# A change to a kernel

A Trainium2 kernel in raw Bass. Each change is traced through the code before it is run; then its result is given, and at the end why.

## The inputs

From the reference program:

~~~python
D_MODEL = 2048
BATCH = 1
SEQ = 1024
DEPTH = 1
DEC_BATCH = 8
DEC_SEQ = 4
PAST_LEN = 8192
PAGE_SIZE = 128
ML_H = 4
ML_W = D_MODEL // 2
ML_DH = ML_W // ML_H
SA_H = 4
SA_W = D_MODEL // 4
SA_DH = SA_W // SA_H
MEM_H = 4
MEM_W = D_MODEL // 4
MEM_DH = MEM_W // MEM_H
MIX_W = ML_W + SA_W + MEM_W
IDX_H = 8
IDX_D = 64
IDX_SCALE = (IDX_H * IDX_D) ** -0.5
TOPK_MAX = 256
N_MEM = 256
CHUNK = 64
Q_BLOCK = 128
ROPE_THETA = 10000.0
EPS = 1e-6
F32 = jnp.float32
IN_SPLITS = (
    ('ml_q', ML_W), ('ml_k', ML_W), ('ml_v', ML_W), ('ml_o', ML_W), ('ml_z', ML_W),
    ('ml_i', ML_H), ('ml_f', ML_H),
    ('sa_q', SA_W), ('sa_k', SA_W), ('sa_v', SA_W), ('sa_z', SA_W),
    ('idx_q', IDX_H * IDX_D), ('idx_k', IDX_D), ('idx_w', IDX_H),
    ('mem_q', MEM_W), ('mem_z', MEM_W),
)
IN_W = sum(w for _, w in IN_SPLITS)
kernel_name = 'hymba_mlstm_dsa_memory_decode_step'
_drawn_inputs = setup_inputs
def setup_inputs(seed: int = 0) -> dict:
    key = jax.random.key(seed)
    ks = jax.random.split(key, 24)
    n_pages = PAST_LEN // PAGE_SIZE
    n_used = DEC_BATCH * n_pages
    n_pool = n_used + (n_used + 3) // 4
    def nrm(k, shape, s=1.0):
        return s * jax.random.normal(k, shape, F32)
    page_table = jax.random.permutation(ks[10], n_pool)[:n_used].reshape(DEC_BATCH, n_pages).astype(jnp.int32)
    b_gates = jnp.concatenate([nrm(ks[14], (DEPTH, ML_H), 0.1), 3.0 + nrm(ks[15], (DEPTH, ML_H), 0.5)], axis=-1)
    return {
        'x_prompt': nrm(ks[0], (BATCH, SEQ, D_MODEL)),
        'x_sample': nrm(ks[1], (DEC_BATCH, DEC_SEQ, D_MODEL)),
        'state_mlstm_C': nrm(ks[2], (DEPTH, DEC_BATCH, ML_H, ML_DH, ML_DH), 0.05),
        'state_mlstm_n': nrm(ks[3], (DEPTH, DEC_BATCH, ML_H, ML_DH), 0.5),
        'state_mlstm_m': nrm(ks[4], (DEPTH, DEC_BATCH, ML_H)),
        'cache_k': nrm(ks[5], (DEPTH, n_pool, PAGE_SIZE, SA_H, SA_DH)),
        'cache_v': nrm(ks[6], (DEPTH, n_pool, PAGE_SIZE, SA_H, SA_DH)),
        'cache_kidx': nrm(ks[7], (DEPTH, n_pool, PAGE_SIZE, IDX_D)),
        'cache_mem_k': nrm(ks[8], (DEPTH, DEC_BATCH, N_MEM, MEM_H, MEM_DH)),
        'cache_mem_v': nrm(ks[9], (DEPTH, DEC_BATCH, N_MEM, MEM_H, MEM_DH)),
        'page_table': page_table,
        'mem_prompt': nrm(ks[11], (BATCH, N_MEM, D_MODEL)),
        'g_pre': 1.0 + nrm(ks[12], (DEPTH, D_MODEL), 0.05),
        'w_in': nrm(ks[13], (DEPTH, D_MODEL, IN_W), D_MODEL ** -0.5),
        'b_gates': b_gates,
        'g_head': 1.0 + nrm(ks[16], (DEPTH, ML_W), 0.05),
        'w_mem_k': nrm(ks[17], (DEPTH, D_MODEL, MEM_W), D_MODEL ** -0.5),
        'w_mem_v': nrm(ks[18], (DEPTH, D_MODEL, MEM_W), D_MODEL ** -0.5),
        'g_mem': 1.0 + nrm(ks[19], (DEPTH, D_MODEL), 0.05),
        'w_out': nrm(ks[20], (DEPTH, MIX_W, D_MODEL), MIX_W ** -0.5),
        'g_post': 1.0 + nrm(ks[21], (DEPTH, D_MODEL), 0.05),
    }
def setup_inputs(seed=0):
    import zlib
    import numpy as np
    out = dict(_drawn_inputs(seed))
    spreads = {}
    factors = {}
    for name, (base, spread) in spreads.items():
        noise = np.random.default_rng([zlib.crc32(name.encode()), seed]).standard_normal(out[name].shape)
        drawn = base * np.exp(spread * noise) if base else spread * noise
        out[name] = jnp.asarray(drawn.astype(out[name].dtype))
    for name, factor in factors.items():
        out[name] = (out[name] * factor).astype(out[name].dtype)
    return out
~~~

## The kernel

This version passes the check below. Parts that the changes do not touch are left out, as marked.

~~~python
import math
from contextlib import ExitStack
import numpy as np
import concourse.bass as bass
from concourse import mybir
F32 = mybir.dt.float32
I32 = mybir.dt.int32
U32 = mybir.dt.uint32
ALU = mybir.AluOpType
ACT = mybir.ActivationFunctionType
AX = mybir.AxisListType.X
P = 128
D = 2048
KT = D // P
SEQ = 1024
DEC_B, DEC_T = 8, 4
NS = DEC_B * DEC_T
TOK = SEQ + NS
QT = SEQ // P
ML_H, ML_D = 4, 256
ML_W = ML_H * ML_D
CHUNK = P
NCH = SEQ // CHUNK
H, DH = 4, 128
HW = H * DH
IDX_H, IDX_D = 8, 64
# ... lines 27 to 33 left out
C_I = 5 * ML_W
C_F = C_I + ML_H
C_SQ = C_F + ML_H
C_SK, C_SV, C_SZ, C_IQ = (C_SQ + HW * j for j in range(1, 5))
C_IK = C_IQ + IDX_H * IDX_D
C_IW = C_IK + IDX_D
C_MQ = C_IW + IDX_H
C_MZ = C_MQ + HW
IN_W = C_MZ + HW
A_BLOCKS, A_W = 8, (IN_W - C_I) // 8
B_BLOCKS, B_W = C_I // 512, 512
# ... lines 45 to 47 left out
class Order:
    def __init__(self, eng, sem, passed=None):
        self.passed = passed
        self.eng, self.sem, self.total, self.i, self.per = eng, sem, 0, None, 0
# ... lines 52 to 60 left out
    def step(self, ins):
        self(ins)
        self.then()
    def loop(self, n, per):
        with self.eng.Fori(0, n) as i:
            begin, self.i, self.per = self.total, i, per
            yield i
            assert self.total - begin == per, (self.total - begin, per)
            self.i = None
        self.total = begin + per * n
class Program:
# ... lines 72 to 90 left out
    def sems(self, name, n):
        return [self.sem(f"{name}{j}") for j in range(n)]
    def sb(self, name, shape, dt=F32, at=None):
        return (at or self.outer).enter_context(self.nc.sbuf_tensor(name, shape, dt))
    def ps(self, name, shape, at, dt=F32):
# ... lines 96 to 109 left out
def normalise(k):
# ... lines 111 to 117 left out
    with ExitStack() as st:
# ... lines 119 to 128 left out
        def rows(what):
            return NS if what == 2 else P
# ... lines 131 to 151 left out
        def _(act):
            for n, u, i, what in pairs(act, QT, *rest):
# ... lines 154 to 161 left out
                for b in range(2):
                    nc.scalar.activation(put(4 * b, 4 * b + 4), turn[4 * u + b][:, :, 0:r],
                                         ACT.Copy).then_inc(kept_a, 1)
# ... lines 165 to 174 left out
        def _(dve):
# ... lines 176 to 178 left out
            for n, u, i, what in pairs(dve, QT, *rest):
# ... lines 180 to 182 left out
                nc.vector.tensor_scalar(ms[0:r, u:u + 1], ss[0:r, u:u + 1], 1.0 / D, EPS, ALU.mult,
                                        ALU.add).then_inc(meaned, 1)
# ... lines 185 to 212 left out
N_TILES = QT + 1
P_BANKS = 6
# ... lines 215 to 220 stand in the diff
        self.copied = k.sem(f"bank_copied_{tag}")
        self.stored = k.sems(f"stored_{tag}", P_BANKS)
    def rows(self, t):
        return (t * P, P) if t < QT else (SEQ, NS)
    def load(self, sp, b, u):
        sp.wait_ge(self.free, b + 1)
        for part in range(2):
            sp.dma_start(self.k.w[:, u, 8 * part:8 * part + 8, 0:self.w],
                         self.k.w_in_v[:, 8 * part:8 * part + 8, bass.ds(b * self.w + self.c0, self.w)]
                         ).then_inc(self.loaded[u], 16)
    def store(self, sp, b, u, i):
        for t in range(N_TILES):
            r0, r = self.rows(t)
            m = N_TILES * u + t
            sp.wait_ge(self.copied, i * 2 * N_TILES + m + 1 + P_BANKS)
            sp.dma_start(self.k.proj[r0:r0 + r, bass.ds(b * self.w + self.c0, self.w)],
                         self.k.pout[0:r, m % P_BANKS, 0:self.w]).then_inc(self.stored[m % P_BANKS], 16)
    def sync(self, sp, before_last=lambda: None):
        self.load(sp, 0, 0)
        with sp.Fori(0, self.n // 2 - 1) as i:
# ... lines 241 to 246 left out
        before_last()
# ... lines 248 to 266 stand in the diff
        k = self.k
        per = 2 * N_TILES
        with pe.Fori(0, self.n // 2) as i:
            for u in range(2):
                pe.wait_ge(self.loaded[u], i * 32 + 32)
                for t in range(N_TILES):
                    r0, r = self.rows(t)
                    m = N_TILES * u + t
                    pe.wait_ge(self.copied, i * per + m + 1)
                    for c in range(KT):
                        last = k.nc.tensor.matmul(k.bank[m % P_BANKS][0:r, 0:self.w],
                                                  k.xT[:, c, r0:r0 + r], k.w[:, u, c, 0:self.w],
                                                  start=c == 0, stop=c == KT - 1)
                    last.then_inc(self.done, 1)
                pe.wait_ge(self.done, i * per + N_TILES * (u + 1))
                pe.sem_inc(self.free, 1)
class Gates:
    def __init__(self, k, st):
        S = k.sem
        T = lambda name, shape: k.sb("gate_" + name, shape, F32, at=st)
        self.k = k
        self.loaded, self.steps, self.acted, self.ready, self.order, self.stored = (
            S("gates_loaded"), S("gate_steps"), S("gate_act"), S("gate_rows_ready"), S("gate_order"), S("gates_stored"))
        self.tables = [T(n, [ML_H, TOK]) for n in ("i", "f", "lf", "b", "m", "t", "rst", "isf")]
        self.small = [T("bias", [ML_H, 2])] + [T(n, [ML_H, 16]) for n in ("m0", "mp", "mn", "bl", "dk")]
    def load(self, sp):
# ... lines 293 to 295 left out
        for c, dst in ((C_I, gi), (C_F, gf)):
            sp.dma_start(dst[:, :], k.proj[:, c:c + ML_H].rearrange("t h -> h t")).then_inc(g_in, 16)
# ... lines 298 to 301 left out
    def store(self, sp):
# ... lines 303 to 306 left out
        for j, x in enumerate((bb, lf, gf, t1, gi)):
            sp.dma_start(k.grows[j, :, :], x[:, :]).then_inc(self.stored, 16)
        sp.dma_start(k.gdecay[:, :], dk[:, :]).then_inc(self.stored, 16)
        sp.dma_start(outs["prompt_m"][:, :], mm[:, SEQ - 1:SEQ]).then_inc(self.stored, 16)
        sp.dma_start(outs["sample_m"].rearrange("b h -> h b"),
                     mm[:, SEQ:TOK].rearrange("p (c t) -> p c t", t=DEC_T)[:, :, DEC_T - 1]).then_inc(self.stored, 16)
    def scalar(self, act):
        nc, g_abs, g_act = self.k.nc, self.steps, self.acted
        gi, _, lf, _, mm, t1, _, _ = self.tables
        dk = self.small[5]
        act.wait_ge(g_abs, 1)
        nc.scalar.activation(t1[:], t1[:], ACT.Exp, scale=-1.0).then_inc(g_act, 1)
        act.wait_ge(g_abs, 2)
        nc.scalar.activation(t1[:], t1[:], ACT.Ln).then_inc(g_act, 1)
        act.wait_ge(g_abs, 3)
        nc.scalar.activation(lf[:], lf[:], ACT.Exp).then_inc(g_act, 1)
        nc.scalar.activation(gi[:], gi[:], ACT.Exp).then_inc(g_act, 1)
        nc.scalar.activation(t1[:], mm[:], ACT.Exp, scale=-1.0).then_inc(g_act, 1)
        nc.scalar.activation(dk[:], dk[:], ACT.Exp).then_inc(g_act, 1)
    def vector(self, dve):
        nc, g_abs, g_act, g_in, g_order = self.k.nc, self.steps, self.acted, self.loaded, self.ready
        order = Order(dve, self.order)
# ... lines 329 to 371 left out
def project_first(k):
    nc, ins, outs = k.nc, k.ins, k.outs
    pr = Projection(k, "a", A_BLOCKS, A_W, C_I)
# ... lines 375 to 377 left out
        k.bank = [k.ps(f"bank{j}", [P, 512], st) for j in range(P_BANKS)]
        mbank = [k.ps(f"mbank{j}", [P, 512], st) for j in range(2)]
        k.w = k.sb("w", [P, 2, KT, 512], at=st)
        k.pout = k.sb("pout", [P, P_BANKS, 512], at=st)
# ... lines 382 to 428 left out
def rotate(k):
    nc, ins, outs = k.nc, k.ins, k.outs
    n_in = 5
    loaded = k.sems("rot_loaded", 2)
# ... lines 433 to 435 left out
    stored, passed = k.sems("rot_stored", 2), k.sem("pe_wait_passed")
# ... lines 437 to 439 left out
    with ExitStack() as st:
# ... lines 441 to 448 left out
        tb = k.sb("rot_tb", [P, 4, IDX_H + 1, IDX_D // 2], at=st)
# ... lines 450 to 507 left out
        def _(pe):
# ... lines 509 to 511 left out
            for n, u, i, what in pairs(pe, QT, "sample"):
                r = tile(n, what)[1]
                for g in range(5):
# ... lines 515 to 529 left out
                    if g == 4:
                        pe.sem_inc(passed, 1)
# ... lines 532 to 538 left out
        def _(act):
            for u in range(2):
                act.sem_inc(stored[u], 64)
            slots = (T_MQ, T_Q, T_K, T_IQ, T_IK)
            for n, u, i, what in pairs(act, QT, "sample"):
                r0, r = tile(n, what)
                cols = bass.ds(r0, r) if what is None else slice(r0, r0 + r)
                act.wait_ge(stored[u], i * 64 + 64)
                for g, s in enumerate(slots):
                    act.wait_ge(k.group_turned, 5 * n + g + 1)
                    w, m = (4, P) if g < 4 else (1, IDX_D)
                    nc.scalar.activation(keep[0:m, u, s:s + w, 0:r], banks[g][0:m, 0:w, 0:r],
                                         ACT.Copy).then_inc(kept, 1)
                act.wait_ge(kept, 5 * n + 10)
                who = "prompt" if what is None else "sample"
                rows = cols if what is None else slice(0, NS)
                act.dma_start(outs[f"{who}_k"][rows, :], rqk[0:r, u, H:2 * H, :].rearrange("p h d -> p (h d)")
                              ).then_inc(stored[u], 16)
                act.dma_start(outs[f"{who}_kidx"][rows, :], rix[0:r, u, IDX_H, :]).then_inc(stored[u], 16)
                act.dma_start(k.headT[:, 0:T_IK, cols], keep[:, u, 0:T_IK, 0:r]).then_inc(stored[u], 16)
# ... lines 559 to 562 left out
                act.dma_start(k.headT[0:IDX_D, T_IK, cols], keep[0:IDX_D, u, T_IK, 0:r]).then_inc(stored[u], 16)
            act.wait_ge(stored[0], 64 * (QT // 2 + 2))
            act.wait_ge(stored[1], 64 * (QT // 2 + 1))
S_COLS = PAST // 4 + DEC_T
MID = -3.15e38
def select(k):
    nc, ins = k.nc, k.ins
    pr = Projection(k, "b", B_BLOCKS, B_W, 0)
    S = k.sem
# ... lines 572 to 576 left out
    ki_in, q_in, q_free = S("kiT_loaded"), k.sems("qiT_loaded", 2), S("qiT_free")
    dots, relus, accs, biased = S("dots_ready"), S("relu_ready"), S("score_summed"), S("score_biased")
    order_sem, dve_passed, pool_passed = S("select_dve_order"), S("dve_wait_passed"), S("pool_wait_passed")
    sel_ready, (sel_out,) = S("selection_ready"), k.queue_sems("selection_stored", 1)
# ... lines 581 to 586 stand in the diff
    with ExitStack() as st:
        bank = [k.ps(f"sbank{j}", [P, 512], st) for j in range(8)]
        k.bank = bank
        k.w = k.sb("w_b", [P, 2, KT, 512], at=st)
        k.pout = k.sb("pout_b", [P, P_BANKS, 512], at=st)
# ... lines 592 to 594 left out
        qiT = k.sb("qiT", [P, 2, 4, P], at=st)
        relu = k.sb("relu", [P, 4, 512], at=st)
# ... lines 597 to 642 left out
        def _(sp):
            sp.dma_start(pti[:], ins["page_table"].rearrange("(p b) j -> (b j) p", b=2)).then_inc(k.pti_in, 16)
            for s2 in range(2):
                rows = slice(64 * s2, 64 * s2 + 64)
# ... lines 647 to 683 left out
        def _(pool):
# ... lines 685 to 694 left out
            for g in range(4):
                rows = slice(NS * g, NS * g + NS)
# ... lines 697 to 734 left out
        def _(pe):
# ... lines 736 to 790 left out
            for m, mm, tile, u, f, i in items(pe):
                if f == 0:
                    pe.wait_ge(q_in[u], 16 if i is None else i * 16 + 32)
                for h in range(IDX_H):
                    rows = slice(64 * (h % 2), 64 * (h % 2) + 64)
# ... lines 796 to 805 left out
        def _(act):
            for n in range(UNITS):
# ... lines 808 to 810 left out
                nc.scalar.activation(ktT[:, n % 2, 0:4, :].rearrange("p a b -> p (a b)"), bank[4][:, :],
                                     ACT.Copy).then_inc(kt_a, 1)
# ... lines 813 to 821 left out
            nc.scalar.activation(relu[:, (n - 1) % 2, :], bank[6 + (n - 1) % 2][:, :], ACT.Relu).then_inc(relu_s, 1)
# ... lines 823 to 825 left out
            for m, mm, tile, u, f, i in items(act):
                for h in range(IDX_H):
# ... lines 828 to 834 stand in the diff
            order(nc.vector.memset(qz[:], 0.0))
# ... lines 836 to 839 left out
            for b in range(DEC_B):
                for s2 in range(2):
                    rows = slice(64 * s2, 64 * s2 + 64)
# ... lines 843 to 864 left out
            nc.vector.tensor_tensor(ss[:, S_COLS - DEC_T:], bank[7][:, 0:4], nbias[:], ALU.add).then_inc(s_copied, 1)
# ... lines 866 to 868 left out
            nc.vector.tensor_tensor(rid[:, 0:PAST // 4].rearrange("p (s j) -> p s j", j=N_PAGES),
                                    ptf[:].unsqueeze(1).to_broadcast([P, 32, N_PAGES]),
                                    sstep[:].unsqueeze(2).to_broadcast([P, 32, N_PAGES]),
                                    ALU.add).then_inc(rid_ready, 1)
            nc.vector.tensor_copy(rid[:, S_COLS - DEC_T:], newrid[:]).then_inc(rid_ready, 1)
            dve.sem_inc(accs, 4)
            for m, mm, tile, u, f, i in items(dve):
# ... lines 876 to 882 left out
                nc.vector.tensor_scalar(dst, kpos[:], qr, NEG, ALU.is_gt, ALU.mult).then_inc(biased, 1)
                dve.wait_ge(biased, m + 1)
                for h in range(IDX_H):
                    dve.wait_ge(relus, m * 8 + h + 5)
                    if h:
                        dve.wait_ge(accs, m * 8 + h + 4)
# ... lines 889 to 948 left out
SCALE = DH ** -0.5
class Attention:
    def __init__(self, k, sems, t0, tiles, width, slot_q, biased, col_z, col_out, before):
        self.k, self.s, self.t0, self.tiles, self.width = k, sems, t0, tiles, width
        self.slot_q, self.biased, self.cz, self.co = slot_q, biased, col_z, col_out
        self.tb = before
    def load(self, sp, t, u):
        k, s = self.k, self.s
        rows = bass.ds(t * P + self.t0 * P, P)
# ... lines 958 to 977 left out
    def tensor(self, pe):
        k, s, nc, w = self.k, self.s, self.k.nc, self.width
        kT, v = (k.kT, k.v) if self.biased else (k.mkT, k.mv)
        nb = (w + 511) // 512
        base = self.tb * H
        with pe.Fori(0, self.tiles // 2) as i:
            def dots(j):
                u, h = j // H, j % H
                if h == 0:
                    pe.wait_ge(s.loaded[u], i * 32 + (16 * self.tb + 32))
# ... lines 988 to 1001 left out
            def mix(j):
# ... lines 1003 to 1005 left out
                pe.wait_ge(s.o_free, i * 8 + (j + base + 1))
# ... lines 1007 to 1010 left out
                last.then_inc(s.mixed, 1)
# ... lines 1012 to 1019 left out
    def scalar(self, act):
        k, s, nc, w = self.k, self.s, self.k.nc, self.width
        base = self.tb * H
# ... lines 1023 to 1032 stand in the diff
                nc.scalar.activation(k.p[:, j % 2, 0:w], src, ACT.Exp, bias=k.nm[:, j % 2:j % 2 + 1],
                                     scale=1.0 if self.biased else SCALE,
                                     accum_out=k.rs[:, j % 2:j % 2 + 1]).then_inc(s.p_ready, 1)
            def keep(j):
                act.wait_ge(s.turned, i * 8 + (j + base + 1))
                act.wait_ge(s.mixed, i * 8 + (j + base + 1))
                c = min(w, 512)
                nc.scalar.activation(k.pT[:, j % 2, 0:c], k.bank[4][:, 0:c], ACT.Copy).then_inc(s.kept_a, 1)
            for j in range(2 * H + 1):
                if j < 2 * H:
                    weigh(j)
                if j:
                    keep(j - 1)
    def vector(self, dve, order):
# ... lines 1047 to 1053 stand in the diff
                dve.wait_ge(s.dotted, i * 8 + (j + base + 1))
                if self.biased:
                    if j % H == 0:
                        dve.wait_ge(s.bias_in[u], i * 16 + (8 * self.tb + 16))
                    for b in range(nb):
                        c = slice(512 * b, min(w, 512 * b + 512))
                        order(nc.vector.scalar_tensor_tensor(
                            k.lg[:, q, c], k.bank[2 * q + b][:, 0:c.stop - c.start], SCALE,
                            k.bias[:, u, c], ALU.mult, ALU.add))
# ... lines 1063 to 1070 left out
            def keep(j):
                q = j % 2
                dve.wait_ge(s.turned, i * 8 + (j + base + 1))
                if w > 512:
                    dve.wait_ge(s.mixed, i * 8 + (j + base + 1))
# ... lines 1076 to 1079 left out
                if not self.biased:
                    dve.sem_inc(s.read, 1)
                order.step(nc.vector.reciprocal(k.rr[:, q:q + 1], k.rs[:, q:q + 1]))
                dve.sem_inc(s.p_free, 1)
            def finish(j):
                u, h, q = j // H, j % H, j % 2
# ... lines 1086 to 1106 stand in the diff
                if j >= 2:
                    finish(j - 2)
# ... lines 1109 to 1112 left out
def attend(k):
    nc, ins, outs = k.nc, k.ins, k.outs
    S = k.sem
# ... lines 1116 to 1122 stand in the diff
    new_stored, small_in = S("new_kv_stored"), S("decode_small_loaded")
    mk_turned, mk_kept = S("memk_turned"), S("memk_kept")
    lk_ready, lk_turned, pd_max, pd_exp, pd_ready, pd_turned = (
        S("dec_logits"), S("dec_logits_turned"), S("dec_max"), S("dec_exp"), S("dec_p_ready"), S("dec_p_turned"))
    mkd_in, mkd_free, qz_ready = k.sems("dec_memk_loaded", 2), S("dec_memk_free"), S("dec_query_slot")
# ... lines 1128 to 1135 left out
    with ExitStack() as st:
        bank = k.bank = [k.ps(f"abank{j}", [P, 512], st) for j in range(8)]
        k.kT, k.v = k.sb("kT", [P, H, SEQ], at=st), k.sb("v", [P, QT, HW], at=st)
        k.mkT, k.mv = k.sb("mkT", [P, H, N_MEM], at=st), k.sb("mv", [P, 2, HW], at=st)
        k.qT, k.z = k.sb("qT", [P, 2, H, P], at=st), k.sb("z", [P, 2, HW], at=st)
# ... lines 1141 to 1147 stand in the diff
        mvd = vg[:, 0:N_C, :]
        lk, pdT, pmT = (k.sb(x, [P, 2, P], at=st) for x in ("lk", "pdT", "pmT"))
# ... lines 1150 to 1156 left out
        mqT, mkd = k.sb("mqT", [P, H, NS], at=st), k.sb("mkd", [P, 2, 2, HW], at=st)
# ... lines 1158 to 1166 left out
        def _(sp):
            for t in range(DEC_T):
                for dst, src in ((k.kn4, outs["sample_k"]), (k.vn4, outs["sample_v"])):
                    sp.dma_start(dst[t, :, :, :], src.rearrange("(b t) c -> b t c", t=DEC_T)[:, t:t + 1, :]
                                 .to_broadcast([DEC_B, DEC_T, HW])).then_inc(new_stored, 16)
# ... lines 1172 to 1194 left out
            for j, c in enumerate((C_SZ, C_MZ)):
                sp.dma_start(zd[:, j, :], k.proj[SEQ:TOK, c:c + HW]).then_inc(out_in, 16)
# ... lines 1197 to 1318 left out
        def _(dve):
# ... lines 1320 to 1365 left out
            for i in order.loop(N_C // 4, 4):
                for c in range(4):
                    dve.wait_ge(pz_used, i * 4 + (c + 1))
                    order.step(nc.vector.memset(pz[:, c, :], 0.0))
                    cols = bass.ds(i * 32 + 16 * (c // 2), 16)
                    nc.vector.tensor_copy(pz[:, c, cols], pmT[:, c % 2, cols]).then_inc(pz_ready, 1)
            def own_head(dst, src):
                order.step(nc.vector.tensor_scalar(dst[:], src[:, 0:DH], hm[:, 0:1], None, ALU.mult))
                for h in range(1, H):
                    order.step(nc.vector.scalar_tensor_tensor(dst[:], src[:, h * DH:(h + 1) * DH], hm[:, h:h + 1],
                                                              dst[:], ALU.mult, ALU.add))
            dve.wait_ge(closed, 1)
            own_head(oc, bank[6])
# ... lines 1379 to 1385 stand in the diff
            for i in order.loop(N_B // 4, 4):
                for c in range(4):
                    dve.wait_ge(pz_used, i * 4 + (N_C + c + 1))
                    order.step(nc.vector.memset(pz[:, c, :], 0.0))
# ... lines 1390 to 1393 left out
            for n in range(DEC_T):
                order.step(nc.vector.scalar_tensor_tensor(ob[:], vn[:, n, :], pd[:, TOPK + n:TOPK + n + 1], ob[:],
# ... lines 1396 to 1404 left out
def mlstm(k):
    nc, ins, outs = k.nc, k.ins, k.outs
    S = k.sem
    consts_in, filled, order_sem = S("mlstm_consts"), S("ones_and_zeros"), S("mlstm_dve_order")
    rows_in, cols_turned, cols_kept = S("gate_rows_loaded"), S("gate_cols_turned"), S("gate_cols_kept")
    loaded, a_stored = k.sems("chunk_loaded", 2), k.sems("a_stored", 2)
    turned, qk_kept, qs_ready = S("qk_turned"), S("qkT_kept"), S("scaled_q_ready")
    s_done, e_ready, dt_ready, sd_ready = S("qk_dots"), S("log_decay"), S("decay_ready"), S("weights_ready")
# ... lines 1413 to 1419 stand in the diff
    d_dots, d_dt, d_sd = S("dec_dots"), S("dec_decay"), S("dec_weights")
    st_in, st_stored = k.sems("state_loaded", 4), k.sems("state_stored", 4)
# ... lines 1422 to 1425 left out
    d_bank_free, wo_in, passed = S("dec_banks_free"), S("w_out_first_loaded"), S("wait_passed")
    K_SCALE = ML_D ** -0.5
    with ExitStack() as st:
        bank = [k.ps(f"mbank_{j}", [P, 512], st) for j in range(8)]
        T = lambda name, shape, dt=F32: k.sb("ml_" + name, shape, dt, at=st)
        rowb = T("rows_everywhere", [P, 2, ML_H, TOK])
        cols = T("cols", [P, NCH + 1, 3, ML_H])
        dkb = T("decay_everywhere", [P, ML_H, 16])
        cmask, gain = T("causal", [P, P]), T("gain", [P, ML_W])
        qin, kin, oin, zin = (T(n, [P, 2, ML_W]) for n in ("q", "k", "o", "z"))
        vin = T("v", [P, 2, ML_H, V1])
        state = T("state", [P, ML_H, 2, V1])
# ... lines 1438 to 1444 stand in the diff
        junk = T("junk", [P, ML_D])
        nrow = T("nrow", [2 * ML_H, P])
        ds = T("dec_states", [P, 4, 2, V1])
        dmask, drow = T("dec_mask", [NS, NS]), T("dec_row_of", [NS, DEC_B])
        dqT, dkT = T("dec_qT", [P, 8, NS]), T("dec_kT", [P, 8, NS])
        dq1, dk1 = T("dec_q_slot", [P, 2, 2, NS]), T("dec_k_slot", [NS, 2, ML_D])
        dkw = T("dec_kw", [NS, ML_W])
        nin, nT, nnT, nout = T("n_in", [NS, ML_D]), T("nT", [P, 2, NS]), T("nnT", [P, 2, NS]), T("n_out", [NS, ML_D])
        zero = T("zero", [P, NS])
        block = st.enter_context(nc.Block())
        @block.sync
        def _(sp):
# ... lines 1457 to 1463 left out
            sp.dma_start(gain[:, :], ins["g_head"][0:1, :].partition_broadcast(P)).then_inc(consts_in, 16)
            sp.dma_start(dmask[:, :], ins["dec_causal"][:, :]).then_inc(consts_in, 16)
            sp.dma_start(drow[:, :], ins["dec_row_of"][:, :]).then_inc(consts_in, 16)
            def load(rows, r, u, sem):
                for dst, c in ((qin, C_Q), (kin, C_K), (oin, C_O), (zin, C_Z)):
                    sp.dma_start(dst[0:r, u, :], k.proj[rows, c:c + ML_W]).then_inc(sem, 16)
# ... lines 1470 to 1478 left out
            def store(c, u):
                sp.wait_ge(a_ready, c * ML_H + (2 * ML_H + ML_H))
                sp.dma_start(k.hcat[bass.ds(c * P, P), 0:ML_W], a[:, u, :]).then_inc(a_stored[u], 16)
# ... lines 1482 to 1508 left out
            sp.wait_ge(a_ready, 8 + NCH * ML_H + ML_H)
            sp.dma_start(k.hcat[SEQ:TOK, 0:ML_W], a[0:NS, 0, :]).then_inc(d_out, 16)
# ... lines 1511 to 1515 left out
            for u in range(2):
                sp.wait_ge(a_stored[u], 16 * (NCH // 2 + 1))
        @block.vector
        def _(dve):
# ... lines 1520 to 1529 left out
            dve.wait_ge(cols_kept, 2)
# ... lines 1531 to 1544 stand in the diff
                                                          small[0:r, q, 0:1], ALU.max, ALU.max))
                nc.vector.reciprocal(small[0:r, q, 0:1], small[0:r, q, 0:1]).then_inc(rd_ready, 1)
            def output(n, q, r, psum, u, h):
                dve.wait_ge(rooted, n)
                order.step(nc.vector.tensor_tensor(small[0:r, q, 3:4], small[0:r, q, 3:4], small[0:r, q, 0:1], ALU.mult))
# ... lines 1550 to 1556 stand in the diff
                    dve.wait_ge(num_done, i * 8 + (j + 1))
                    nc.vector.tensor_tensor(
# ... lines 1559 to 1567 left out
                        ALU.mult, ALU.mult).then_inc(sd_ready, 1)
                def finish(j):
# ... lines 1570 to 1575 stand in the diff
                for j in range(2 * ML_H):
                    u, h, q = j // ML_H, j % ML_H, j % 2
                    if j + 1 < 2 * ML_H:
                        scaled_q(j + 1)
                        weights(j + 1)
                    if j and h == 0:
# ... lines 1582 to 1599 stand in the diff
            dve.wait_ge(pn_turned, 1)
# ... lines 1601 to 1620 left out
            with dve.Fori(0, DEC_B) as b:
                for h in range(ML_H):
# ... lines 1623 to 1634 left out
                    for c in range(2):
                        nc.vector.scalar_tensor_tensor(
                            ds[:, h, c, :], ds[:, h, c, :], dkb[:, h, bass.ds(b + 8, 1)],
                            bank[4 + 2 * (h % 2) + c][:, 0:V1], ALU.mult, ALU.add).then_inc(d_c, 1)
# ... lines 1639 to 1645 stand in the diff
            for h in range(ML_H):
                q = h % 2
                if h >= 2:
                    order.then()
                denominator(0, q, NS, bank[h], cols[0:NS, NCH, 1, h:h + 1])
# ... lines 1651 to 1655 left out
        def _(act):
            act.wait_ge(cols_turned, 1)
            nc.scalar.activation(cols[:, 0:NCH].rearrange("p c a h -> p (c a h)"), bank[7][:, 0:12 * NCH],
                                 ACT.Copy).then_inc(cols_kept, 1)
# ... lines 1660 to 1669 stand in the diff
                    act.wait_ge(qs_ready, i * 8 + (j + 1))
                    act.wait_ge(s_done, i * 8 + (j + 1))
                    nc.scalar.activation(qkT[:, j % 2, :, :].rearrange("p a b -> p (a b)"), bank[j % 2][:, :],
                                         ACT.Copy).then_inc(qk_kept, 1)
# ... lines 1674 to 1676 left out
                    nc.scalar.activation(dt[:, j % 2, :], ee[:, j % 2, :], ACT.Exp,
                                         bias=cols[:, bass.ds(i * 2 + u, 1), 0, h]).then_inc(dt_ready, 1)
                keep(0)
                keep(1)
# ... lines 1681 to 1690 stand in the diff
                                         scale=small[:, j % 2, 0:1],
                                         accum_out=small[:, j % 2, 1:2]).then_inc(sq_ready, 1)
            act.wait_ge(e_ready, NCH * ML_H + ML_H)
            act.wait_ge(sd_ready, NCH * ML_H + 2)
# ... lines 1695 to 1702 stand in the diff
                act.wait_ge(rd_ready, n)
                nc.scalar.activation(junk[0:NS, :], bank[h][0:NS, 0:ML_D], ACT.Square, scale=small[0:NS, h % 2, 0:1],
                                     accum_out=small[0:NS, h % 2, 1:2]).then_inc(sq_ready, 1)
        @block.gpsimd
        def _(pool):
            pool.wait_ge(rows_in, 48)
            pool.wait_ge(cols_kept, 4)
# ... lines 1710 to 1720 stand in the diff
                    pool.wait_ge(dt_ready, i * 8 + (j + 1))
                    nc.gpsimd.tensor_tensor(ee[:, q, :], rowb[:, 0, h, bass.ds(i * 2 * P + u * P, P)], cmask[:],
                                            ALU.add).then_inc(e_ready, 1)
                def weighted(j):
                    u, h, q = j // ML_H, j % ML_H, j % 2
                    if h == 0:
                        pool.wait_ge(loaded[u], i * 80 + 80)
# ... lines 1728 to 1734 left out
                for j in range(2 * ML_H):
# ... lines 1736 to 1738 left out
                        weighted(j + 1)
# ... lines 1740 to 1746 stand in the diff
                nc.gpsimd.tensor_tensor(ee[0:NS, 0, h * NS:(h + 1) * NS], rowb[0:NS, 0, h, SEQ:TOK], dmask[:],
                                        ALU.add).then_inc(e_ready, 1)
            pool.wait_ge(dk_in, 80)
            for h in range(ML_H):
# ... lines 1751 to 1757 stand in the diff
                    pool.wait_ge(d_kv, b * ML_H + (h + 1))
                    pool.sem_inc(passed, 1)
# ... lines 1760 to 1762 left out
            for h in range(ML_H):
                root(NCH * ML_H + h + 1, h % 2, NS)
        @block.tensor
        def _(pe):
            for sem, v in ((num_done, 2), (s_done, 2), (sd_ready, 2), (sq_ready, 1), (gate_used, 1),
# ... lines 1768 to 1776 left out
            with pe.Fori(0, NCH // 2) as i:
                def turn(j):
                    u, h = j // ML_H, j % ML_H
                    if h == 0:
                        pe.wait_ge(loaded[u], i * 80 + 80)
# ... lines 1782 to 1872 left out
def project_out(k):
    nc, ins, outs = k.nc, k.ins, k.outs
    S = k.sem
    w_in_, g_in, h_in, y_out = k.sems("w_out_loaded", O_B), S("g_post_loaded"), k.sems("h_x_loaded", 2), k.sems("y_stored", 2)
    turned, hT_a, hT_v, done, used = S("h_turned"), S("hT_by_act"), S("hT_by_dve"), S("out_bank_ready"), S("hT_used")
# ... lines 1878 to 1880 left out
    with ExitStack() as st:
# ... lines 1882 to 1889 left out
        def rows(n):
            if isinstance(n, int) and n == QT:
                return NS, slice(SEQ, TOK), ins["x_sample"][:, :], outs["y_sample"][:, :]
            at = bass.ds(n * P, P)
            return P, at, ins["x_prompt"][at, :], outs["y_prompt"][at, :]
        def tiles(eng, order=None, per=0):
# ... lines 1896 to 2017 left out
        k.proj = k.scratch("proj", [TOK, IN_W])
# ... lines 2019 to 2112 left out
def kernel(**inputs):
# ... lines 2114 to 2118 left out
    ins = {n: nc.dram_tensor(f"in_{n}", a.shape, mybir.dt.from_np(a.dtype), kind="ExternalInput").ap()
# ... lines 2120 to 2124 left out
~~~

## The check

Each version is built for the chip and then run in the instruction-level simulator with its race detector on. The run must end, and the outputs must be finite and agree with the reference within bounds. A version can fail by a data race, a semaphore race, a deadlock, NaN or inf, wrong values, a read of memory that it has not written, or a refusal by the build. The simulator fills memory that was never written with NaN and refuses most reads of bytes that still belong to an earlier tile.

## Change 1, to the kernel above

~~~diff
--- before.py
+++ after.py
@@ -215,6 +215,7 @@
 class Projection:
     def __init__(self, k, tag, n_blocks, width, col0):
         self.k, self.n, self.w, self.c0 = k, n_blocks, width, col0
+        self.between = []
         self.loaded = k.sems(f"w_loaded_{tag}", 2)
         self.free = k.sem(f"w_free_{tag}")
         self.done = k.sem(f"bank_ready_{tag}")
@@ -248,19 +249,26 @@
         self.store(sp, self.n - 1, 1, i)
         for j in range(P_BANKS):
             sp.wait_ge(self.stored[j], 16 * (self.n * N_TILES // P_BANKS + 1))
-    def scalar(self, act):
+    def scalar(self, act, *segments):
         for j in range(P_BANKS):
             act.sem_inc(self.stored[j], 16)
         act.sem_inc(self.copied, P_BANKS)
+        first = 0
+        for n, function in segments or ((self.n // 2, ACT.Copy),):
+            with act.Fori(first, first + n) as i:
+                self.evacuate(act, i, function)
+            first += n
+            if first < self.n // 2 and self.between:
+                self.between.pop(0)()
+    def evacuate(self, act, i, function):
         per = 2 * N_TILES
-        with act.Fori(0, self.n // 2) as i:
-            for m in range(per):
-                r = self.rows(m % N_TILES)[1]
-                j = m % P_BANKS
-                act.wait_ge(self.done, i * per + m + 1)
-                act.wait_ge(self.stored[j], (i * (per // P_BANKS) + m // P_BANKS) * 16 + 16)
-                self.k.nc.scalar.activation(self.k.pout[0:r, j, 0:self.w], self.k.bank[j][0:r, 0:self.w],
-                                            ACT.Copy).then_inc(self.copied, 1)
+        for m in range(per):
+            r = self.rows(m % N_TILES)[1]
+            j = m % P_BANKS
+            act.wait_ge(self.done, i * per + m + 1)
+            act.wait_ge(self.stored[j], (i * (per // P_BANKS) + m // P_BANKS) * 16 + 16)
+            self.k.nc.scalar.activation(self.k.pout[0:r, j, 0:self.w], self.k.bank[j][0:r, 0:self.w],
+                                        function).then_inc(self.copied, 1)
     def credit(self, pe):
         pe.sem_inc(self.free, 2)
     def tensor(self, pe):
@@ -581,6 +589,7 @@
     rid_ready, cand_ready, adr_ready, gc_ready = S("rid_ready"), S("cand_ready"), S("adr_ready"), S("rid_clamped")
     rid_out, cand_out, vals_in, adr_out, adr_in, g1_done, g2_done = k.queue_sems("selected_dma", 7)
     k_in, k_free, qb_in = k.queue_sems("k_gathered", 4), S("k_free"), k.queue_sems("qb_loaded", 2)
+    z_in, z_done, z_out = k.sems("z_loaded", 2), S("z_silu"), k.sems("z_stored", 2)
     qb_free, kidx_set = S("qb_free"), S("kidx_set")
     k.pti_in, k.dots_s = S("pti_loaded"), S("key_dots_ready")
     UNITS = 32
@@ -828,7 +837,26 @@
                     act.wait_ge(dots, m * 8 + h + 1)
                     act.wait_ge(accs, m * 8 + h + 1)
                     nc.scalar.activation(relu[:, h % 4, :], bank[h % 4][:, :], ACT.Relu).then_inc(relus, 1)
-            pr.scalar(act)
+            def silu_of_groups():
+                act.wait_ge(accs, 84)
+                zslot = [qiT[:, c, :, :].rearrange("p a b -> p (a b)") for c in range(2)]
+                with act.Fori(0, QT) as i:
+                    places = [k.proj[bass.ds(i * P, P), c:c + HW] for c in (C_SZ, C_MZ)]
+                    for c, at in enumerate(places):
+                        act.wait_ge(z_out[c], i * 16 + 16)
+                        act.dma_start(zslot[c], at).then_inc(z_in[c], 16)
+                    for c, at in enumerate(places):
+                        act.wait_ge(z_in[c], i * 16 + 16)
+                        nc.scalar.activation(zslot[c], zslot[c], ACT.Silu).then_inc(z_done, 1)
+                        act.wait_ge(z_done, i * 2 + (c + 1))
+                        act.dma_start(at, zslot[c]).then_inc(z_out[c], 16)
+                for c in range(2):
+                    act.wait_ge(z_out[c], 16 * (QT + 1))
+            for c in range(2):
+                act.sem_inc(z_out[c], 16)
+            pr.between = [silu_of_groups]
+            pr.scalar(act, (3 * ML_W // B_W // 2, ACT.Copy), (ML_W // B_W // 2, ACT.Sigmoid),
+                      (ML_W // B_W // 2, ACT.Silu))
         @block.vector
         def _(dve):
             order = Order(dve, order_sem, dve_passed)
@@ -1023,10 +1051,6 @@
         with act.Fori(0, self.tiles // 2) as i:
             def weigh(j):
                 u, h = j // H, j % H
-                if h == 0:
-                    act.wait_ge(s.loaded[u], i * 32 + (16 * self.tb + 32))
-                    act.wait_ge(s.gated, i * 2 + (self.tb + u + 1))
-                    nc.scalar.activation(k.ez[:], k.z[:, u, :], ACT.Exp, scale=-1.0).then_inc(s.ez_ready, 1)
                 act.wait_ge(s.max_ready, i * 8 + (j + base + 1))
                 act.wait_ge(s.p_free, i * 8 + (j + base + 1))
                 src = k.lg[:, j % 2, 0:w] if self.biased else k.bank[2 * (j % 2)][:, 0:w]
@@ -1047,7 +1071,7 @@
         k, s, nc, w = self.k, self.s, self.k.nc, self.width
         base = self.tb * H
         nb = (w + 511) // 512
-        per = 2 * H * ((nb if self.biased else 1) + 1) + 4
+        per = 2 * H * ((nb if self.biased else 1) + 1)
         for i in order.loop(self.tiles // 2, per):
             def logits(j):
                 u, q = j // H, j % 2
@@ -1086,21 +1110,14 @@
                 dve.wait_ge(s.mixed, i * 8 + (j + base + 3))
                 hd = slice(h * DH, (h + 1) * DH)
                 if h == 0:
+                    dve.wait_ge(s.loaded[u], i * 32 + (16 * self.tb + 32))
                     dve.wait_ge(s.ho_stored[u], i * 16 + (8 * self.tb + 16))
                 nc.vector.scalar_tensor_tensor(k.ho[:, u, hd], k.bank[6 + q][:, 0:DH], k.rr[:, q:q + 1],
-                                               k.sz[:, u, hd], ALU.mult, ALU.mult).then_inc(s.finished, 1)
+                                               k.z[:, u, hd], ALU.mult, ALU.mult).then_inc(s.finished, 1)
                 dve.wait_ge(s.finished, i * 8 + (j + base + 1))
                 dve.sem_inc(s.o_free, 1)
-            def gate(u):
-                dve.wait_ge(s.ez_ready, i * 2 + (self.tb + u + 1))
-                order.step(nc.vector.tensor_scalar(k.ez[:], k.ez[:], 1.0, None, ALU.add))
-                order.step(nc.vector.reciprocal(k.ez[:], k.ez[:]))
-                nc.vector.tensor_tensor(k.sz[:, u, :], k.z[:, u, :], k.ez[:], ALU.mult).then_inc(s.gated, 1)
-                dve.wait_ge(s.gated, i * 2 + (self.tb + u + 2))
             for j in range(2 * H + 2):
                 if j < 2 * H:
-                    if j % H == 0:
-                        gate(j // H)
                     logits(j)
                 if 1 <= j <= 2 * H:
                     keep(j - 1)
@@ -1116,7 +1133,7 @@
     s = Signals()
     s.tile_free, s.finished, s.read, s.dotted = S("tile_free"), S("head_finished"), S("dots_read"), S("dots_done")
     s.p_ready, s.kept_a, s.kept_v, s.turned = S("p_ready"), S("pT_by_act"), S("pT_by_dve"), S("p_turned")
-    s.o_free, s.mixed, s.gated, s.ez_ready = S("o_free"), S("pv_done"), S("silu_ready"), S("ez_ready")
+    s.o_free, s.mixed = S("o_free"), S("pv_done")
     s.max_ready, s.p_free = S("max_ready"), S("p_free")
     s.loaded, s.bias_in, s.ho_stored = k.sems("tile_loaded", 2), k.sems("bias_loaded", 2), k.sems("ho_stored", 2)
     keys_in, mem_in, order_sem = S("keys_loaded"), S("mem_loaded"), S("attend_order")
@@ -1141,7 +1158,7 @@
         k.bias, k.lg = k.sb("bias", [P, 2, SEQ], at=st), k.sb("lg", [P, 2, SEQ], at=st)
         mk = k.lg[:, 0, :].rearrange("p (c n) -> p c n", c=2)
         k.p, k.pT = k.sb("p", [P, 2, SEQ], at=st), k.sb("pT", [P, 2, SEQ], at=st)
-        k.ez, k.sz, k.ho = k.sb("ez", [P, HW], at=st), k.sb("sz", [P, 2, HW], at=st), k.sb("ho", [P, 2, HW], at=st)
+        k.ho = k.sb("ho", [P, 2, HW], at=st)
         k.nm, k.mx, k.rs, k.rr = (k.sb(x, [P, 2], at=st) for x in ("nm", "mx", "rs", "rr"))
         VR = 32
         vg = k.sb("vg", [P, VR, HW], at=st)
@@ -1379,7 +1396,7 @@
             dve.sem_inc(out_ready, 1)
             dve.sem_inc(dec_clear, 1)
             for free, slots in ((s.tile_free, 2), (s.read, 2), (s.kept_v, 1), (s.o_free, 2), (s.p_free, 2),
-                                (s.gated, 1), (s.mixed, 2), (s.ho_stored[0], 16), (s.ho_stored[1], 16)):
+                                (s.mixed, 2), (s.ho_stored[0], 16), (s.ho_stored[1], 16)):
                 dve.sem_inc(free, slots)
             for r in runs:
                 r.vector(dve, order)
@@ -1413,7 +1430,7 @@
     kw_ready, kv_done, num_done, c_done = S("weighted_k"), S("kv_done"), S("numerator"), S("state_updated")
     rd_ready, sq_ready, ms_ready, rooted, a_ready = (
         S("inv_denominator"), S("h_squares"), S("h_mean"), S("h_rstd"), S("a_ready"))
-    ex_ready, gate_used, zg_ready, gg_ready = S("oz_exp"), S("oz_used"), S("z_gain"), S("output_gate")
+    gate_used, zg_ready, gg_ready = S("gate_used"), S("z_gain"), S("output_gate")
     pn_turned, pn_ready, pc_out = S("prompt_n_turned"), S("prompt_n_ready"), S("prompt_state_stored")
     dk_in, d_turned, d_kept, d_pool, d_wide = (
         S("dec_loaded"), S("dec_turned"), S("dec_kept"), S("dec_pool"), S("dec_wide"))
@@ -1438,7 +1455,7 @@
         qkT, qs = T("qkT", [P, 2, 4, P]), T("qs", [P, 2, 2, P])
         ee, dt, sd = (T(n, [P, 2, P]) for n in ("ee", "dt", "sd"))
         kw = T("kw", [P, 2, ML_D])
-        eo, ez, gg = (T(n, [P, ML_W]) for n in ("eo", "ez", "gg"))
+        gg = T("gg", [P, ML_W])
         a = T("a", [P, 2, ML_W])
         r12 = a[0:3 * ML_H].rearrange("p u n -> p (u n)")[:, 0:TOK]
         small = T("small", [P, 2, 4])
@@ -1531,14 +1548,9 @@
             for x in (cols[:, 0:NCH, 2, :], cols[0:NS, NCH, 2, :]):
                 nc.vector.tensor_scalar(x, x, K_SCALE, None, ALU.mult).then_inc(cols_kept, 1)
             dve.wait_ge(consts_in, 64)
-            def out_gate(r, n_g):
-                dve.wait_ge(ex_ready, 2 * n_g)
-                order.step(nc.vector.tensor_scalar(ez[0:r], ez[0:r], 1.0, None, ALU.add))
-                order.step(nc.vector.scalar_tensor_tensor(eo[0:r], eo[0:r], 1.0, ez[0:r], ALU.add, ALU.mult))
-                order.step(nc.vector.reciprocal(eo[0:r], eo[0:r]))
+            def out_gate(r, u, n_g):
                 dve.wait_ge(zg_ready, n_g)
-                nc.vector.tensor_tensor(gg[0:r], eo[0:r], gg[0:r], ALU.mult).then_inc(gg_ready, 1)
-                dve.wait_ge(gg_ready, n_g)
+                nc.vector.tensor_tensor(gg[0:r], gg[0:r], oin[0:r, u, :], ALU.mult).then_inc(gg_ready, 1)
             def denominator(n, q, r, psum, emn):
                 order.step(nc.vector.tensor_scalar(small[0:r, q, 0:1], psum[0:r, ML_D:V1], -1.0, None, ALU.mult))
                 order.step(nc.vector.scalar_tensor_tensor(small[0:r, q, 0:1], psum[0:r, ML_D:V1], emn,
@@ -1550,7 +1562,7 @@
                 hd = slice(h * ML_D, (h + 1) * ML_D)
                 nc.vector.scalar_tensor_tensor(a[0:r, u, hd], psum[0:r, 0:ML_D], small[0:r, q, 3:4], gg[0:r, hd],
                                                ALU.mult, ALU.mult).then_inc(a_ready, 1)
-            for i in order.loop(NCH // 2, 2 * 3 + 16 + 8):
+            for i in order.loop(NCH // 2, 16 + 8):
                 def scaled_q(j):
                     u, h = j // ML_H, j % ML_H
                     dve.wait_ge(qk_kept, i * 8 + (j + 1))
@@ -1570,6 +1582,7 @@
                     u, h = j // ML_H, j % ML_H
                     if h == 0:
                         dve.wait_ge(a_stored[u], i * 16 + 16)
+                        dve.wait_ge(gg_ready, i * 2 + (u + 1))
                     output(i * 8 + (j + 1), j % 2, P, bank[3 + j % 2], u, h)
                 scaled_q(0)
                 weights(0)
@@ -1582,18 +1595,18 @@
                         finish(j - 1)
                         dve.wait_ge(a_ready, i * 8 + (j + 8))
                         dve.sem_inc(gate_used, 1)
-                    if h == 0:
-                        out_gate(P, i * 2 + (u + 1))
                     dve.wait_ge(num_done, i * 8 + (j + 3))
                     denominator(j, q, P, bank[3 + q], cols[:, bass.ds(i * 2 + u, 1), 1, h])
+                    if h:
+                        finish(j - 1)
                     dve.wait_ge(kv_done, i * 8 + (j + 3))
                     dve.wait_ge(c_done, i * 16 + (2 * j + 2))
                     for c in range(2):
                         nc.vector.scalar_tensor_tensor(
                             state[:, h, c, :], state[:, h, c, :], dkb[:, h, bass.ds(i * 2 + u, 1)],
                             bank[5 + c][:, 0:V1], ALU.mult, ALU.add).then_inc(c_done, 1)
-                    if h:
-                        finish(j - 1)
+                    if h == 0:
+                        out_gate(P, u, i * 2 + (u + 1))
                 finish(2 * ML_H - 1)
                 dve.wait_ge(a_ready, i * 8 + 16)
                 dve.sem_inc(gate_used, 1)
@@ -1639,7 +1652,8 @@
                     dve.wait_ge(d_c, n * 2 + 2)
                     dve.sem_inc(d_bank_free, 1)
                     nc.vector.tensor_copy(nnT[:, :, bass.ds(b * ML_H + h, 1)], ds[:, h, :, ML_D:V1]).then_inc(d_n, 1)
-            out_gate(NS, NCH + 1)
+            out_gate(NS, 0, NCH + 1)
+            dve.wait_ge(gg_ready, NCH + 1)
             dve.wait_ge(d_close, 1)
             dve.wait_ge(a_stored[0], 16 * (NCH // 2 + 1))
             base = NCH * ML_H
@@ -1660,10 +1674,6 @@
             nc.scalar.activation(cols[0:NS, NCH].rearrange("p a h -> p (a h)"), bank[7][0:NS, 12 * NCH:12 * (NCH + 1)],
                                  ACT.Copy).then_inc(cols_kept, 1)
             act.wait_ge(cols_kept, 2)
-            def oz(r, u, n_g):
-                act.wait_ge(gate_used, n_g)
-                nc.scalar.activation(eo[0:r], oin[0:r, u, :], ACT.Exp, scale=-1.0).then_inc(ex_ready, 1)
-                nc.scalar.activation(ez[0:r], zin[0:r, u, :], ACT.Exp, scale=-1.0).then_inc(ex_ready, 1)
             with act.Fori(0, NCH // 2) as i:
                 def keep(j):
                     act.wait_ge(turned, i * 8 + (j + 1))
@@ -1681,10 +1691,6 @@
                 for j in range(2 * ML_H):
                     if j + 2 < 2 * ML_H:
                         keep(j + 2)
-                    if j % ML_H == 0:
-                        u = j // ML_H
-                        act.wait_ge(loaded[u], i * 80 + 80)
-                        oz(P, u, i * 2 + (u + 1))
                     act.wait_ge(sq_ready, i * 8 + (j + 1))
                     act.wait_ge(rd_ready, i * 8 + (j + 1))
                     nc.scalar.activation(junk[:, :], bank[3 + j % 2][:, 0:ML_D], ACT.Square,
@@ -1695,8 +1701,6 @@
             for h in range(ML_H):
                 nc.scalar.activation(dt[0:NS, 0, h * NS:(h + 1) * NS], ee[0:NS, 0, h * NS:(h + 1) * NS], ACT.Exp,
                                      bias=cols[0:NS, NCH, 0, h:h + 1]).then_inc(d_dt, 1)
-            act.wait_ge(dk_in, 80)
-            oz(NS, 0, NCH + 1)
             for h in range(ML_H):
                 n = NCH * ML_H + h + 1
                 act.wait_ge(sq_ready, n)
@@ -1710,11 +1714,14 @@
             pool.wait_ge(consts_in, 64)
             def root(n, q, r):
                 pool.wait_ge(sq_ready, n + 1)
+                pool.sem_inc(passed, 1)
                 nc.gpsimd.tensor_scalar(small[0:r, q, 2:3], small[0:r, q, 1:2], 1.0 / ML_D, EPS, ALU.mult,
                                         ALU.add).then_inc(ms_ready, 1)
                 pool.wait_ge(ms_ready, n)
                 nc.gpsimd.tensor_tensor(small[0:r, q, 3:4], small[0:r, q, 2:3], k.mhalf[0:r, :], ALU.pow
                                         ).then_inc(rooted, 1)
+            def z_gate(r, u):
+                nc.gpsimd.tensor_tensor(gg[0:r], zin[0:r, u, :], gain[0:r], ALU.mult).then_inc(zg_ready, 1)
             with pool.Fori(0, NCH // 2) as i:
                 def log_decay(j):
                     u, h, q = j // ML_H, j % ML_H, j % 2
@@ -1740,7 +1747,7 @@
                     if j % ML_H == 0:
                         u = j // ML_H
                         pool.wait_ge(gate_used, i * 2 + (u + 1))
-                        nc.gpsimd.tensor_tensor(gg[:], zin[:, u, :], gain[:], ALU.mult).then_inc(zg_ready, 1)
+                        z_gate(P, u)
                     root(i * 8 + (j + 1), j % 2, P)
             pool.wait_ge(dt_ready, NCH * ML_H + 2)
             for h in range(ML_H):
@@ -1751,7 +1758,7 @@
                 nc.gpsimd.tensor_scalar(dkw[:, h * ML_D:(h + 1) * ML_D], kin[0:NS, 0, h * ML_D:(h + 1) * ML_D],
                                         cols[0:NS, NCH, 2, h:h + 1], None, ALU.mult).then_inc(d_pool, 1)
             pool.wait_ge(gate_used, NCH + 1)
-            nc.gpsimd.tensor_tensor(gg[0:NS], zin[0:NS, 0, :], gain[0:NS], ALU.mult).then_inc(zg_ready, 1)
+            z_gate(NS, 0)
             pool.wait_ge(d_pool, 4)
             with pool.Fori(0, DEC_B) as b:
                 for h in range(ML_H):
~~~

### Trace

1. Hunks, in order.
 - `Projection`: `between`, segmented `scalar`, new `evacuate` with a function argument; touches `bank`, `pout`, `copied`, `stored`.
 - `select` sems: `z_in`, `z_done`, `z_out`.
 - `select` act: `silu_of_groups`, which uses `qiT` and `k.proj` columns C_SZ and C_MZ; segments Copy, Sigmoid, Silu.
 - `Attention`: the exp gate on act and DVE is removed, `per` loses 4, `finish` reads `k.z`, and a `loaded` wait is added.
 - `attend`: `gated`, `ez_ready`, `ez`, `sz` removed.
 - `mlstm`: `eo`, `ez`, `ex_ready`, `oz` removed; `out_gate` reads `oin`; `finish` moved before the state update; loop count 24; `root` gains an increment of `passed`; `z_gate`.

2. Segments. B has 5120/512 = 10 blocks, so 5 trips of 1024 columns. `3 * ML_W // B_W // 2` = 3, then 1 and 1, giving Fori(0,3), (3,4), (4,5). The columns are q, k, v, then o, then z, so Sigmoid falls on o and Silu on z. `i` stays absolute: trip 3, m=0 waits `done` 55 and `stored[0]` 3*3*16+16 = 160, as before. `evacuate` covers m=0..17 over nine tiles and two slots, so the sample rows are transformed too. A has 8 blocks and no segments: one Fori(0,4), and `first < 4` is false. Both `activation` operands are PSUM in and SBUF out on ScalarE, which is legal. Closed.

3. Is `accs` 84 the end of scoring? The credit is `dve.sem_inc(accs, 4)`. The `q_in` wait is 16 outside the loop and i*16+32 inside, which fits six tiles with two slots: tiles 2 and 3, then 4 to 7. With 512-wide pieces that is 2*1 + 4*2 = 10 items, 80 sums, 84 in all. The item generator is left out, but the numbers agree. Act has itself waited `dots` for every item, so the PE reads of `qiT` are finished, and PE waited for the `qiT` loads. Overwriting `qiT` is ordered.

4. Does the wait for 84 hang? All relus are issued before `pr.scalar`, and the wait comes after three trips. The printed DVE loop waits for `biased`, `relus` and `accs`, none of which needs later projection trips. PE and SP can stall on `copied` meanwhile. A DVE wait on something SP does in `before_last` would close a cycle, but no printed line shows one.

5. `silu_of_groups` by hand. Slots are 4*128 = 512 = HW floats. Trip 0: `z_out[c]` 16 from the credit, load, `z_in[c]` 16, in-place Silu, `z_done` 1 then 2, store. Trip 7: `z_out` 128, `z_in` 128, `z_done` 15 and 16. The end waits 144 = 16 + 8*16. Each semaphore has one DMA in flight, so the Trainium skill's DMA page warning about two DMAs sharing a semaphore does not apply. The store waits for the Silu, and the next load waits for the store. B stores columns below 5120, and C_SZ lies above C_I = 5120, so DRAM ranges are disjoint. Only rows 0..1023 change; the decode `zd` reads rows SEQ..TOK, still raw, and its own gate path is not edited.

6. `Attention` counts. Two gates of two ordered steps gave the +4; now biased work costs nb+1 per head, consistent with the removed 4. `finish` waits `loaded[u]` at i*32 + 16*tb + 32; over the two biased runs together, first trip 32, last trip of four 128, so both loads of the tile have landed. `k.z` now holds the Silu result written in `select`, whose act waits out its stores.

7. Is `k.z` reused too early? Its last read moves from the gate to the finish of head 3, at j=5 for u=0. The reload is governed by `tile_free`, whose credit of 2 is printed; its later increments and the load's wait are among left-out lines (958 to 977, 988 to 1019, 1063 to 1070, 1109 to 1112). A release right after dots would be early; one after `finish` would be safe. No printed line shows an early release, so this stays a residual risk.

8. `mlstm` order counts. Eight `denominator` calls at 2 steps is 16, eight `output` calls at 1 is 8: 24. `out_gate` no longer uses the order.

9. Who orders `oin` for DVE, since act's `loaded` wait went? `zg_ready` comes from `z_gate`, after Pool's `weighted` waited `loaded[u]` for that chunk: weighted(0) before z_gate for u=0, weighted(4) at j=3 before u=1. In decode Pool waits `dk_in` 80 first. The read is ordered. Reuse of `oin` by a later load must come after chunk reads; the left-out wait cannot name the removed `ex_ready`.

10. `gg`. Pool writes after `gate_used`; DVE multiplies after `zg_ready`; `finish` at h=0 waits `gg_ready` i*2+u+1, so the same-engine read after write, which the Trainium skill's VectorE page says needs a semaphore, is covered. Trip 0: 1 and 2; last trip 7 and 8; decode 9 with its own wait. At j=4 `finish(3)`, the `a_ready` wait and the `gate_used` increment precede Pool's rewrite.

11. Does moving `finish(j-1)` ahead hang? It waits `rooted` for j-1, which needs act's square of j-1 and Pool's root. At DVE step j, scaled_q(j+1), weights(j+1) and the state update of j-1 are already issued, and denominator(j-1) signalled `rd_ready`. None of the printed waits behind that root needs the state update of j. `small` slots alternate and finish(j-2) preceded denominator(j). At j=0, `out_gate` needs only z_gate, gated by the credit of 1.

12. `pool.sem_inc(passed, 1)`: no printed line waits on this semaphore; it merely follows a wait. Removed act waits on `dk_in` guarded only the deleted reads, since its squares read PSUM after `sq_ready` and `rd_ready`.

13. Weighing. Values match o sigmoid and z Silu. The riskiest new access is DVE's read of `k.z` in `finish`; its landing is closed by `dve.wait_ge(s.loaded[u], ...)`, while its reuse hangs on unseen `tile_free` lines. The rest closes on printed waits. The forecast is a pass, with a data race on `k.z` as the main alternative.

Verdict before the run: it passes the check (chance of passing: 69 in 100).

### Result

The version passed the check.

## Why change 1 passed

A near version failed with a data race:

~~~text
RaceCondition: Single-core race (core 0)
WRITE(relu) without proper synchronization with prior op READ(relu) which is DVE instruction #945, but this WRITE is only synchronized with DVE instructions through #290. The current op is SDMA packets on HWDGE queue of Activation (qActDynamicHW) engines 0,1,2,3,4,5,6,7,8,9,10,11,12,13,14,15 (#37 on engine 0).
Prior Instruction I-5253 : DVE MaxIndex out=[dt.uint32@c2s_set:[[8, 32], [1, 8]]] in=[dt.float32@m2_set:[[8, 32], [1, 8]], dt.float32@relu_set+1024:[[2048, 32], [1, 1024]]]  update:S[select_dve_order]++1
[cut]
~~~

From that version to this one:

~~~diff
--- before.py
+++ after.py
@@ -840,14 +840,15 @@
             def silu_of_groups():
                 act.wait_ge(accs, 84)
+                zslot = [qiT[:, c, :, :].rearrange("p a b -> p (a b)") for c in range(2)]
                 with act.Fori(0, QT) as i:
                     places = [k.proj[bass.ds(i * P, P), c:c + HW] for c in (C_SZ, C_MZ)]
                     for c, at in enumerate(places):
                         act.wait_ge(z_out[c], i * 16 + 16)
-                        act.dma_start(relu[:, 2 + c, :], at).then_inc(z_in[c], 16)
+                        act.dma_start(zslot[c], at).then_inc(z_in[c], 16)
                     for c, at in enumerate(places):
                         act.wait_ge(z_in[c], i * 16 + 16)
-                        nc.scalar.activation(relu[:, 2 + c, :], relu[:, 2 + c, :], ACT.Silu).then_inc(z_done, 1)
+                        nc.scalar.activation(zslot[c], zslot[c], ACT.Silu).then_inc(z_done, 1)
                         act.wait_ge(z_done, i * 2 + (c + 1))
-                        act.dma_start(at, relu[:, 2 + c, :]).then_inc(z_out[c], 16)
+                        act.dma_start(at, zslot[c]).then_inc(z_out[c], 16)
                 for c in range(2):
                     act.wait_ge(z_out[c], 16 * (QT + 1))
~~~

The easiest place to break was the scratch for the new Silu pass. `silu_of_groups` loads, transforms and stores 512-float tiles on the Activation queue while other engines are still inside `select`, so its buffer must have no remaining reader.

The near version used `relu[:, 2 + c, :]`. Its message names the pair: an Activation-queue DMA write to `relu` against DVE `MaxIndex` #945, with the DMA synchronised only with DVE through #290. The operand `relu_set+1024`, 1024 elements long in rows of 2048, is exactly slots 2 and 3. So DVE was still using those slots as scratch, likely for selection after the score sums; the lines are left out. `act.wait_ge(accs, 84)` covers the sums and not that later reader.

This version changes only the buffer: `zslot = [qiT[:, c, :, :]...]`. The matmuls that read `qiT` are left out; its semaphore names and PE's `q_in` waits point to PE's index dots as its reader. ScalarE itself waited `act.wait_ge(dots, m * 8 + h + 1)` for every item before `pr.scalar`, and PE waited `q_in` before reading, so loads and reads are behind it. `z_out`, `z_in` and `z_done` then order each load, Silu and store.

The deciding rule, from the message, is that a write must be ordered after every earlier reader of its bytes. The chip was not run.

The trace in hindsight. The forecast was right. Step 3 decided it: it asked whether the `qiT` readers were done and closed that with the `dots` waits. Step 13 put the greatest risk on `k.z`; the near version shows the scratch was the sharper one. 

Several steps rested on left-out lines: the item generator behind 10 items and 84 (step 3), `before_last` (step 4), the "last trip of four" (step 6), `tile_free` (step 7), and `weighted(0)` and the `oin` reload wait (step 9). Step 3 also did not look for `qiT` users in left-out code. The pass shows that 84 is reached, no cycle closes, and no race on `qiT`, `k.z` or `oin` was found in the simulator.

To carry over. When a change borrows an existing buffer as scratch in a phase that overlaps other engines, list every other reader and writer of those exact slots, and check that the wait before the first write covers each of them that does not itself wait for the scratch use to end, and not merely the buffer's original use.
